# A change to a kernel

A Trainium2 kernel in Tile. Each change is traced through the code before it is run; then its result is given, and at the end why.

## The inputs

From the reference program:

~~~python
D_MODEL = 1024
BATCH = 1
SEQ = 512
DEPTH = 4
CHUNK = 64
QBLOCK = 128
ROPE_THETA = 10000.0
EPS = 1e-6
N_MIXERS = 3
N_A = (DEPTH + 2) // 3
N_B = (DEPTH + 1) // 3
N_C = DEPTH // 3
A_WIDTH = D_MODEL
CONV_WIDTH = 3
B_HEADS = 16
B_HEAD_DIM = 64
B_WIDTH = B_HEADS * B_HEAD_DIM
IDX_HEADS = 8
IDX_DIM = 64
IDX_ROPE_DIM = 32
TOPK_MAX = 256
B_IN_COLS = 4 * B_WIDTH + IDX_HEADS * IDX_DIM + IDX_DIM + IDX_HEADS
C_HEADS = 16
C_Q_LORA = 384
C_KV_LORA = 256
C_NOPE = 64
C_ROPE = 32
C_V = 64
C_QK = C_NOPE + C_ROPE
C_WIDTH = C_HEADS * C_V
C_IN_COLS = C_Q_LORA + C_KV_LORA + C_ROPE + C_WIDTH
DEPTH_2 = 1
CTX_LEN = 256
GRID_W = 64
NA_HEADS = 8
HEAD_DIM = 64
NA_WIDTH = NA_HEADS * HEAD_DIM
NA_WIN_ROWS = 8
NA_WIN_COLS = 16
GM_GROUPS = 8
GM_CHUNK = 128
GM_WIDTH = D_MODEL // 2
GM_GROUP_DIM = GM_WIDTH // GM_GROUPS
PEER_HEADS = 8
PEER_N_KEYS = 128
PEER_EXPERTS = PEER_N_KEYS * PEER_N_KEYS
PEER_TOPK = 16
PEER_QDIM = 256
PEER_HALF = PEER_QDIM // 2
PEER_BLOCK = 128
def setup_inputs(seed=0):
    out = dict(first_inputs(seed))
    for name, value in second_inputs(seed + 1).items():
        if name != "x":
            out[name + "_2"] = value
    return out
def setup_inputs(seed=0):
    import zlib
    import numpy as np
    out = dict(_drawn_inputs(seed))
    spreads = {}
    factors = {'a_conv_b': 2.838,
     'b_norm': 4.298,
     'b_q_norm': 8.0,
     'b_k_norm': 8.0,
     'c_norm': 8.0,
     'c_q_lat_norm': 8.0,
     'c_kv_lat_norm': 8.0,
     'c_q_norm': 8.0,
     'c_k_norm': 8.0,
     'ctx_2': 8.0,
     'c_ctx_2': 5.755,
     'ada_b_2': 4.896,
     'norm1_g_2': 28.963,
     'norm2_g_2': 200.0,
     'na_rpb_2': 200.0,
     'gm_ln_g_2': 200.0,
     'gm_bs_2': 64.0,
     'w_proj_a_2': 3.868,
     'final_g_2': 180.287,
     'peer_u_2': 2.773}
    for name, (base, spread) in spreads.items():
        noise = np.random.default_rng([zlib.crc32(name.encode()), seed]).standard_normal(out[name].shape)
        drawn = base * np.exp(spread * noise) if base else spread * noise
        out[name] = __import__('jax').numpy.asarray(drawn.astype(out[name].dtype))
    for name, factor in factors.items():
        out[name] = (out[name] * factor).astype(out[name].dtype)
    return out
~~~

## The kernel

This version passes the check below. Parts that the changes do not touch are left out, as marked.

~~~python
import numpy as np
from contextlib import ExitStack
import concourse.bacc as bacc
import concourse.bass as bass
import concourse.tile as tile
from concourse import bass_utils, mybir
from concourse._compat import with_exitstack
F32 = mybir.dt.float32
F32R = mybir.dt.float32r
I32 = mybir.dt.int32
U32 = mybir.dt.uint32
AF = mybir.ActivationFunctionType
OP = mybir.AluOpType
AX = mybir.AxisListType
PSUM = bass.MemoryType.PSUM
D = 1024
KD = 8
S = 512
# ... lines 19 to 25 stand in the diff
class Stream:
    def __init__(self, nc, pools, units, ahead_load, ahead_split):
        self.nc, (self.raw, self.hi, self.lo) = nc, pools
        self.units, self.pos, self.loaded, self.split = units, 0, 0, 0
        self.al, self.asp = ahead_load, ahead_split
        self.r, self.hl = {}, {}
    def pump(self):
        nc = self.nc
        while self.loaded < min(len(self.units), self.pos + self.al):
            key, ap = self.units[self.loaded]
            t = self.raw.tile([128, ap.shape[1]], F32, name="wraw")
            nc.sync.dma_start(t, ap)
            self.r[self.loaded] = t
            self.loaded += 1
            self._split(self.pos + self.asp)
        self._split(self.pos + self.asp)
    def _split(self, upto):
        nc = self.nc
        while self.split < min(self.loaded, upto):
            t = self.r.pop(self.split)
            n = t.shape[1]
            h = self.hi.tile([128, n], F32R, name="whi")
            nc.scalar.activation(h, t, AF.Copy)
            l = self.lo.tile([128, n], F32R, name="wlo")
            nc.vector.tensor_tensor(l, t, h.bitcast(F32), OP.subtract)
            self.hl[self.split] = (h, l)
            self.split += 1
    def next(self, key):
        assert self.units[self.pos][0] == key, (self.units[self.pos][0], key)
        self.pos += 1
        self.pump()
        return self.hl.pop(self.pos - 1)
@with_exitstack
def program(ctx, tc, A, out, upto=99, dbg=None):
    nc = tc.nc
    V, SC, G, PE = nc.vector, nc.scalar, nc.gpsimd, nc.tensor
    dbg = dbg or {}
    const = ctx.enter_context(tc.tile_pool(name="const", bufs=1))
    bigp = ctx.enter_context(tc.tile_pool(name="big", bufs=5))
    wraw = ctx.enter_context(tc.tile_pool(name="wraw", bufs=2))
    whi = ctx.enter_context(tc.tile_pool(name="whi", bufs=4))
    wlo = ctx.enter_context(tc.tile_pool(name="wlo", bufs=4))
    sm = ctx.enter_context(tc.tile_pool(name="sm", bufs=2))
    w2 = ctx.enter_context(tc.tile_pool(name="w2", bufs=8))
    psp = {n: ctx.enter_context(tc.tile_pool(name="ps" + n, bufs=b, space=PSUM)) for n, b in (("g", 3), ("a", 5))}
    dram = ctx.enter_context(tc.tile_pool(name="dram", bufs=1, space=bass.MemoryType.DRAM))
    def big(shape, dt, name):
        return bigp.tile(shape, dt, name=name, tag="big")
    def bank(shape=(128, S), pool="a"):
        return psp[pool].tile(list(shape), F32, name="bank" + pool, tag="bank" + pool)
    def gbank():
        return bank(pool="g")
    def tmp(shape, dt=F32, name="w2"):
        return w2.tile(shape, dt, name=name, tag="w2")
    ldp = ctx.enter_context(tc.tile_pool(name="ld", bufs=2))
    def loaded(src, shape=(128, S), pool=None):
        t = pool.tile(list(shape), F32, name="z") if pool else ldp.tile(list(shape), F32, name="ld", tag="ld")
        nc.sync.dma_start(t, src)
        return t
    units = []
    def plan(name, order=None):
        a = A[name]
        n = a.shape[0]
        for i in (order if order is not None else range(n)):
            units.append(((name, i), a[i]))
# ... lines 91 to 120 left out
    plan("p_u", list(range(AHEAD)))
    for i in range(128):
        plan("p_v", [i])
        if i + AHEAD < 128:
            plan("p_u", [i + AHEAD])
    W = Stream(nc, (wraw, whi, wlo), units, 4, 2)
# ... lines 127 to 134 left out
    accp = ctx.enter_context(tc.tile_pool(name="acc", bufs=1))
    def rsqrt(v, n, name):
        y = sm.tile([128, n], F32, name="rs_y" + name)
        t = sm.tile([128, n], F32, name="rs_t" + name)
        V.tensor_scalar(y.bitcast(I32), v.bitcast(I32), -0.5, 1597463007.0, OP.mult, OP.add)
        for _ in range(3):
# ... lines 141 to 145 left out
    class Normed:
        def __init__(self, gain, shift=None, n=S, tiles=None):
            self.gain, self.shift, self.n, self.tiles = gain, shift, n, tiles
            self.src = {}
            if shift is None:
                self.alloc()
        def alloc(self):
            self.h, self.l = self.tiles or (big([128, KD, self.n], F32R, "XH"), big([128, KD, self.n], F32R, "XL"))
        def add(self, k, x):
# ... lines 155 to 162 left out
            if self.shift is None:
                SC.activation(self.h[:, k, :], x, AF.Copy, scale=g)
                V.scalar_tensor_tensor(self.l[:, k, :], x, g, self.h[:, k, :].bitcast(F32), OP.mult, OP.subtract)
            else:
                self.src[k] = x
        def form(self, k):
# ... lines 169 to 171 left out
            V.scalar_tensor_tensor(a, self.src[k], self.gain[:, k:k + 1], self.row, OP.mult, OP.mult)
            b = self.shift[:, k:k + 1]
            SC.activation(self.h[:, k, :], a, AF.Identity, bias=b)
            V.scalar_tensor_tensor(self.l[:, k, :], a, b, self.h[:, k, :].bitcast(F32), OP.add, OP.subtract)
        def finish(self, row=True):
            nt = self.n // 128
            ps = bank()
# ... lines 179 to 181 left out
            V.tensor_scalar(v, ps[:, :nt], 1.0 / D, EPS, OP.mult, OP.add)
            self.r = rsqrt(v, nt, "n")
            if row:
                pr = bank()
                for t in range(nt):
                    PE.transpose(pr[:, t * 128:(t + 1) * 128], self.r[:, t:t + 1].to_broadcast([128, 128]), ident)
                self.row = accp.tile([128, self.n], F32, name="row", tag="acc")
                SC.activation(self.row, pr[:, :self.n], AF.Copy)
    def gemm_t(ps, w, xh, xl, kk, o=0):
        h, l = w
        for k in range(kk):
            a, b = (x[:, o + k * 128:o + (k + 1) * 128] for x in (h, l))
            PE.matmul(ps, a, xh[:, k, :], start=k == 0, stop=False)
            PE.matmul(ps, a, xl[:, k, :], start=False, stop=False)
            PE.matmul(ps, b, xh[:, k, :], start=False, stop=k == kk - 1)
    def split(src, h, l, scale=None):
        SC.activation(h, src, AF.Copy)
        V.tensor_tensor(l, src, h.bitcast(F32), OP.subtract)
    def short_conv(j, nrm, after, lp, src, dst, side=None, then=None):
# ... lines 201 to 203 left out
        OH = big([128, KD, S], F32R, "OH")
        OL = big([128, KD, S], F32R, "OL")
        for m in range(KD):
            ps = {}
            for i, part in enumerate(("z", "c", "h", "b")):
                w = W.next((f"a_in{j}", 4 * m + i))
                ps[part] = gbank()
                gemm_t(ps[part], w, nrm.h, nrm.l, KD)
# ... lines 212 to 219 left out
                elif part == "c":
                    c = tmp([128, S])
                    V.tensor_tensor(c, ps["c"], r2, OP.mult)
                elif part == "h":
# ... lines 224 to 226 left out
                    SC.activation(y, u[:, 2:], AF.Identity, scale=conv[:, j, 2, m:m + 1], bias=conv[:, j, 3, m:m + 1])
# ... lines 228 to 231 left out
                else:
                    o = tmp([128, S])
                    V.tensor_tensor(o, ps["b"], y, OP.mult)
                    split(o, OH[:, m, :], OL[:, m, :])
# ... lines 236 to 239 left out
        out_proj(f"a_out{j}", OH, OL, after, src, dst)
    def out_proj(name, oh, ol, after, src, dst, gate=None):
        for m in range(KD):
            w = W.next((name, m))
            xo = loaded(src[:, m, :])
            ps = gbank()
            gemm_t(ps, w, oh, ol, KD)
            x = xo if dst[1] else dst[0][:, m, :]
            if gate is None:
                V.tensor_tensor(x, ps, xo, OP.add)
            else:
                V.scalar_tensor_tensor(x, ps, gate[:, m:m + 1], xo, OP.mult, OP.add)
# ... lines 252 to 257 left out
    pos_i = const.tile([128, NT], I32, name="pos_i")
# ... lines 259 to 261 left out
    rows = const.tile([128, A["rows"].shape[1]], F32, name="rows")
    nc.sync.dma_start(rows, A["rows"].to_broadcast([128, A["rows"].shape[1]]))
    def row(name):
        o, n = ROWS[name]
        return rows[:, o:o + n]
# ... lines 267 to 272 left out
    for i, (turn, rad) in enumerate(((0.25, np.pi / 2), (0.0, 0.0))):
        n_ = tmp([128, NT, 48])
        V.tensor_scalar(n_, ang, float(1 / (2 * np.pi)), turn, OP.mult, OP.add)
        V.tensor_scalar(n_, n_, 12582912.0, 12582912.0, OP.add, OP.subtract)
# ... lines 277 to 284 left out
    def rope_tables(lp, half, lo, g=None, scale=1.0, name="", tiles=None):
        c, s = tiles or (lp.tile([128, NT, 2 * half], F32, name=name + x) for x in "cs")
        for a in range(2):
            d, o = slice(a * half, (a + 1) * half), slice((1 - a) * half, (2 - a) * half)
            sg = -1.0 if a == 0 else 1.0
            if g is None:
                V.tensor_scalar(c[:, :, d], trig[:, 0, :, lo:lo + half], scale, None, OP.mult)
                V.tensor_scalar(s[:, :, d], trig[:, 1, :, lo:lo + half], sg * scale, None, OP.mult)
            else:
                V.scalar_tensor_tensor(c[:, :, d], trig[:, 0, :, lo:lo + half], scale,
                                       g[:, None, d].to_broadcast([128, NT, half]), OP.mult, OP.mult)
                V.scalar_tensor_tensor(s[:, :, d], trig[:, 1, :, lo:lo + half], sg * scale,
                                       g[:, None, o].to_broadcast([128, NT, half]), OP.mult, OP.mult)
        return c, s
    def rope(x, c, s, half, nh, out=None):
# ... lines 300 to 302 left out
        V.tensor_tensor(a, x, c[:, None, :].to_broadcast([128, nh, 2 * half]), OP.mult)
        V.tensor_tensor(b[:, :, :half], x[:, :, half:], s[:, None, :half].to_broadcast([128, nh, half]), OP.mult)
        V.tensor_tensor(b[:, :, half:], x[:, :, :half], s[:, None, half:].to_broadcast([128, nh, half]), OP.mult)
        V.tensor_tensor(x if out is None else out, a, b, OP.add)
    def rope4(x, c, s, half, nh):
# ... lines 308 to 310 left out
        def bc(y):
            return y[:, :, None, :].to_broadcast([128, NT, nh, y.shape[2]])
# ... lines 313 to 316 left out
    def gemm_n(keys, c, kqs, xh, xl, evac, nt=NT):
        us = [W.next(k) for k in keys]
        blocks = [(h[:, q * c:(q + 1) * c], l[:, q * c:(q + 1) * c]) for (h, l), n in zip(us, kqs) for q in range(n)]
        for t in range(nt):
            ps = gbank()[:, :c]
            for k, (wh, wl) in enumerate(blocks):
                a, b = (x[:, k, t * 128:(t + 1) * 128] for x in (xh, xl))
                PE.matmul(ps, a, wh, start=k == 0, stop=False)
                PE.matmul(ps, a, wl, start=False, stop=False)
                PE.matmul(ps, b, wh, start=False, stop=k == len(blocks) - 1)
            evac(t, ps)
    def gemm_m(key, n, xh, xl, scale, out):
        h, l = W.next(key)
        ps = gbank()
# ... lines 331 to 336 left out
        SC.activation(x[:n], ps[:n], AF.Copy)
        p = bank()
# ... lines 339 to 342 left out
    def pair_t(src):
        p = bank()
        for t in range(NT):
            PE.transpose(p[:, t * 128:(t + 1) * 128], src(t), ident)
        h, l = tmp([128, S], F32R), tmp([128, S], F32R)
        split(p, h, l)
        return h, l
    def dots(o, q, k, qs, ks):
        PE.matmul(o, q[0][qs], k[0][ks], start=True, stop=False)
        PE.matmul(o, q[0][qs], k[1][ks], start=False, stop=False)
        PE.matmul(o, q[1][qs], k[0][ks], start=False, stop=True)
    class Fixed:
        def __init__(self, pool, name, tiles):
            self.pool, self.name, self.tiles, self.n = pool, name, tiles, 0
        def tile(self, shape, dt, name, bufs):
            if name != self.name:
                return self.pool.tile(shape, dt, name=name, bufs=bufs)
            self.n += 1
            return self.tiles[self.n % len(self.tiles)]
# ... lines 362 to 364 left out
    def softmax(lg, mask, p, rs, neg=True):
        mn = sm.tile([128, 1], F32, name="mn", bufs=8)
# ... lines 367 to 369 left out
        SC.activation(p, p, AF.Exp, scale=-1.0 if neg else 1.0, bias=mn, accum_out=rs)
    def causal_head(at, po, q, k, qs, masks, vh, vl, rs):
        P = []
        for t in range(NT):
            n = 128 * (t + 1)
            lg = bank()[:, :n]
            dots(lg, q, k, (qs, slice(t * 128, t * 128 + 128)), (qs, slice(0, n)))
            p = at.tile([128, n], F32, name=f"p{t}", bufs=2)
            softmax(lg, masks[t], p, rs[:, t:t + 1])
            P.append(p)
        for b in range(NT):
            n = 128 * (NT - b)
            pt = bank()[:, :n]
            for t in range(b, NT):
                PE.transpose(pt[:, (t - b) * 128:(t - b + 1) * 128], P[t][:, b * 128:(b + 1) * 128], ident)
            h, l = at.tile([128, n], F32R, name=f"ph{b}", bufs=2), at.tile([128, n], F32R, name=f"pl{b}", bufs=2)
            split(pt, h, l)
            o = po[:, b * 128:]
            PE.matmul(o, vh(b), h, start=b == 0, stop=False)
            PE.matmul(o, vh(b), l, start=False, stop=False)
            PE.matmul(o, vl(b), h, start=False, stop=b == NT - 1)
    def sums_inverse(rs):
        V.reciprocal(rs, rs)
        w = tmp([128, NT, 2, 64])
        V.tensor_copy(w, rs.rearrange("p a t -> p t a")[:, :, :, None].to_broadcast([128, NT, 2, 64]))
# ... lines 395 to 415 left out
    def dsa(nrm, after, lp, src, dst):
        cq, sq_ = rope_tables(lp, 32, 0, row("b_q"), -0.125, "rq")
        ck, sk = rope_tables(lp, 32, 0, row("b_k"), 1.0, "rk")
        QS = big([128, 4096], F32, "QS")
# ... lines 420 to 495 left out
        def attend(s_, q, k, v):
            for i in range(2):
# ... lines 498 to 501 left out
                for a in range(2):
                    po = bank()
                    causal_head(at, po, qt, kt, slice(64 * a, 64 * a + 64), masks, lambda b: v[i][:, 0, b],
                                lambda b: v[i][:, 1, b], rs[:, a])
                    gate_head(z, po, a)
                gate_pair(z, rs, OH, OL, 2 * s_ + i)
        at = Fixed(lp, "p3", [QS[:, :512], QS[:, 512:1024]])
# ... lines 509 to 514 left out
        OH = big([128, KD, S], F32R, "OH")
        OL = big([128, KD, S], F32R, "OL")
        for s_ in range(4):
            attend(s_, *done.pop(s_))
            if s_ < 2:
                done[s_ + 2] = project(s_ + 2)
        out_proj("b_out", OH, OL, after, src, dst)
    def mla(nrm, after, lp, src, dst):
        CH = big([128, 5, S], F32R, "CH")
        CL = big([128, 5, S], F32R, "CL")
# ... lines 525 to 530 left out
        lat_ps = bank()
        for i, (m0, m1) in enumerate(((0, 3), (3, 5))):
            acc = tmp([128, S])
            for m in range(m0, m1):
                w = W.next(("c_lat", m))
                ps = gbank()
                gemm_t(ps, w, nrm.h, nrm.l, KD)
                g = gains[:, 32 + m:33 + m]
                SC.activation(CH[:, m], ps, AF.Copy, scale=g)
                V.scalar_tensor_tensor(CL[:, m], ps, g, CH[:, m].bitcast(F32), OP.mult, OP.subtract)
# ... lines 541 to 551 left out
        for i, n in enumerate((384, 256)):
# ... lines 553 to 555 left out
        V.tensor_tensor(fac, rl.rearrange("p (a t) -> p a t", a=2), nrm.r[:, None, :].to_broadcast([128, 2, NT]), OP.mult)
        KR = lp.tile([128, NT, 32], F32, name="KR")
        kr2 = lp.tile([128, NT], F32, name="kr2")
        def ev_kr(t, ps):
            SC.activation(KR[:, t], ps, AF.Copy, scale=nrm.r[:, t:t + 1])
            q2 = sm.tile([128, 32], F32, name="krq")
            SC.activation(q2, KR[:, t], AF.Square, accum_out=kr2[:, t:t + 1])
            rope(KR[:, t, None, :], ck[:, t], sk[:, t], 16, 1)
        gemm_m(("c_kr", 0), 32, nrm.h, nrm.l, nrm.r, ev_kr)
        def project(g):
# ... lines 566 to 570 left out
            elif g == 3:
                v = [CH[:, 0:2], CL[:, 0:2]]
            else:
                v = [lp.tile([128, 2, S], F32R, name="mv2", bufs=2) for _ in range(2)]
            v = [x.rearrange("p a (t d) -> p a t d", t=NT) for x in v]
            ss = sm.tile([128, 2, NT, 4], F32, name="ssm")
            def ev_q(t, ps):
                q2 = tmp([128, 4, 96])
                for i in range(2):
                    SC.activation(Q[i][:, t].rearrange("p h d -> p (h d)"), ps[:, i * 192:(i + 1) * 192], AF.Copy,
                                  scale=fac[:, 0, t:t + 1])
                SC.activation(q2.rearrange("p h d -> p (h d)"), ps, AF.Square, scale=fac[:, 0, t:t + 1])
                V.tensor_reduce(ss[:, 0, t], q2, AX.X, OP.add)
            gemm_n([("c_uqa", g), ("c_uqb", g)], 384, (2, 1), CH[:, 0:3], CL[:, 0:3], ev_q)
            def ev_kv(t, ps):
# ... lines 586 to 588 left out
                SC.activation(q2, ps[:, :, :64], AF.Square, scale=f)
                V.tensor_reduce(ss[:, 1, t], q2, AX.X, OP.add)
                V.tensor_scalar(ss[:, 1, t], ss[:, 1, t], kr2[:, t:t + 1], None, OP.add)
                for i in range(2):
                    SC.activation(K[i][:, t, :, :64], ps[:, 2 * i:2 * i + 2, :64], AF.Copy, scale=f)
                    vh, vl = (v[i][:, j, t].rearrange("p (h d) -> p h d", d=64) for j in range(2))
                    p = ps[:, 2 * i:2 * i + 2, 64:]
                    SC.activation(vh, p, AF.Copy, scale=f)
                    V.scalar_tensor_tensor(vl, p, f, vh.bitcast(F32), OP.mult, OP.subtract)
# ... lines 598 to 601 left out
            for i in range(2):
                h2 = slice(2 * i, 2 * i + 2)
                def rb(a, n):
                    return r[:, a, :, h2, None].to_broadcast([128, NT, 2, n])
# ... lines 606 to 609 left out
                V.tensor_tensor(kn, kn, gg[:, None, None, :].to_broadcast([128, NT, 2, 64]), OP.mult)
                V.tensor_tensor(K[i][:, :, :, 64:], KR[:, :, None, :].to_broadcast([128, NT, 2, 32]), rb(1, 32), OP.mult)
            return Q, K, v
        def attend(g, Q, K, v):
            for i in range(2):
                z = loaded(sz[2 * g + i], pool=lp)
                rs = sm.tile([128, 2, NT], F32, name="rs")
                for a in range(2):
                    parts = []
                    for x in (Q[i], K[i]):
                        p = bank()
# ... lines 621 to 623 left out
                        split(p[:96], h[:96], l[:96])
                        parts.append((h, l))
                    po = bank()
                    causal_head(at, po, parts[0], parts[1], slice(0, 96), masks, lambda b: v[i][:, 0, b],
                                lambda b: v[i][:, 1, b], rs[:, a])
                    gate_head(z, po, a)
                gate_pair(z, rs, OH, OL, 2 * g + i)
        masks = {t: chunk_mask[:, S - 128 * (t + 1):] for t in range(NT)}
        QK = big([128, 4096], F32, "QK")
        at = Fixed(lp, "p3", [QK[:, 3072:3584], QK[:, 3584:]])
        sz = gates_out("c_z", nrm)
        OH = big([128, KD, S], F32R, "OH")
        OL = big([128, KD, S], F32R, "OL")
        done = {0: project(0), 1: project(1)}
        for g in range(4):
            attend(g, *done.pop(g))
            if g < 2:
                done[g + 2] = project(g + 2)
        out_proj("c_out", OH, OL, after, src, dst)
    ada = const.tile([128, 6, KD], F32, name="ada")
    adac = const.tile([128, 2, KD], F32, name="adac")
    def ada_part(lp, n):
        if n == 0:
            cbs = big([128, 2, D], F32, "cbs")
            for i, c in enumerate(("c", "c_ctx")):
                cb = cbs[:, i]
                nc.sync.dma_start(cb, A[c].to_broadcast([128, D]))
                SC.activation(cb, cb, AF.Silu)
                ada_part.cb[i] = cb
        w = lp.tile([128, D], F32, name="adaw", bufs=2)
# ... lines 654 to 663 left out
        if n == 47:
            V.tensor_tensor(ada, ada, adab, OP.add)
            V.tensor_tensor(adac, adac, adab[:, :2], OP.add)
            for i, (a, g) in enumerate(((ada[:, 1], 0), (adac[:, 1], 0), (ada[:, 4], 1))):
# ... lines 668 to 672 left out
    def ctx_norm():
        raw = big([128, KD, 256], F32, "ctx")
        nc.sync.dma_start(raw, A["ctxT"])
        HC = big([128, 2, KD, 256], F32R, "HC")
# ... lines 677 to 683 left out
    def second(nrm, after, lp, src, dst):
        nrm.finish()
        for k in range(KD):
            nrm.form(k)
            nc.sync.dma_start(src[:, k, :], nrm.src[k])
        hc = ctx_norm()
        bs = sm.tile([128, 8], F32, name="gbs")
        nc.sync.dma_start(bs, A["gm_bs"])
        lng = loaded(A["gm_ln"].to_broadcast([128, 512]))
        UV = big([128, 2, NT, 512], F32, "UV")
        stats = sm.tile([128, NT, 2, 6], F32, name="bn", bufs=1)
        def ev_u(c):
            def evac(t, ps):
                SC.activation(UV[:, 0, t, c * 256:(c + 1) * 256], ps, AF.Gelu_apprx_tanh)
            return evac
        def ev_v(c):
            def evac(t, ps):
                v = UV[:, 1, t, c * 256:(c + 1) * 256]
                SC.activation(v, ps, AF.Gelu_apprx_tanh)
                V.bn_stats(stats[:, t, c], v)
                if c:
# ... lines 705 to 709 left out
                    V.tensor_scalar(v, v, mv[:, 0:1], r, OP.subtract, OP.mult)
# ... lines 711 to 716 left out
        def gmlp():
            ws = []
            for a in range(2):
                w, h, l = loaded(A["gm_ws"][:, a * 512:(a + 1) * 512]), tmp([128, 512], F32R), tmp([128, 512], F32R)
                split(w, h, l)
                for g in range(4):
                    ws.append((h[:, g * 128:(g + 1) * 128], l[:, g * 128:(g + 1) * 128]))
            for g in range(8):
                gs = slice(g * 64, (g + 1) * 64)
                h, l = tmp([128, NT, 64], F32R), tmp([128, NT, 64], F32R)
                split(UV[:, 1, :, gs], h, l)
                ps = bank([128, NT, 64])
# ... lines 729 to 731 left out
                V.scalar_tensor_tensor(UV[:, 0, :, gs], ps, bs[:, g:g + 1], UV[:, 0, :, gs], OP.add, OP.mult)
                if g % 2:
                    m = g // 2
                    p = bank()
                    for t in range(NT):
                        PE.transpose(p[:, t * 128:(t + 1) * 128], UV[:, 0, t, m * 128:(m + 1) * 128], ident)
                    split(p, YS[1][:, 0, m], YS[1][:, 1, m])
        YS = {1: big([128, 2, NT, S], F32R, "YB")}
        def project(m):
            KK, VV, QQ = (lp.tile([128, 2, S], F32R, name=n, bufs=2) for n in ("kk", "vv", "qq"))
            CK, CV = (lp.tile([128, 2, 256], F32R, name=n, bufs=2) for n in ("nck", "ncv"))
            w = W.next(("w_k", m))
            pc = gbank()
            gemm_t(pc[:, :256], w, hc.h, hc.l, KD)
            split(pc[:, :256], CK[:, 0], CK[:, 1])
            ps = gbank()
            gemm_t(ps, w, nrm.h, nrm.l, KD)
            x = cols_first(ps)
            for lo, n, to in ((56, 8, 0), (0, 56, 64)):
                h, l = (KK[:, i, to:to + 8 * n].rearrange("p (c r) -> p c r", r=8) for i in range(2))
                split(x[:, lo:lo + n], h, l)
            w = W.next(("w_v", m))
            pc = gbank()
            gemm_t(pc[:, :256], w, hc.h, hc.l, KD)
            vt = tmp([128, 256])
            SC.activation(vt, pc[:, :256], AF.Copy)
            p = bank()
            for b in range(2):
                PE.transpose(p[:, b * 128:(b + 1) * 128], vt[:, b * 128:(b + 1) * 128], ident)
            split(p[:, :256], CV[:, 0], CV[:, 1])
            ps = gbank()
            gemm_t(ps, w, nrm.h, nrm.l, KD)
            x = cols_first(ps)
            vt = tmp([128, S])
            for lo, n, to in ((56, 8, 0), (0, 56, 64)):
                SC.activation(vt[:, to:to + 8 * n].rearrange("p (c r) -> p c r", r=8), x[:, lo:lo + n], AF.Copy)
            p = bank()
            for b in range(NT):
                PE.transpose(p[:, b * 128:(b + 1) * 128], vt[:, b * 128:(b + 1) * 128], ident)
            split(p, VV[:, 0], VV[:, 1])
            w = W.next(("w_q", m))
            ps = gbank()
            gemm_t(ps, w, nrm.h, nrm.l, KD)
            x = cols_first(ps)
            h, l = (QQ[:, i].rearrange("p (c r) -> p c r", r=8) for i in range(2))
            SC.activation(h, x, AF.Copy, scale=0.125)
            V.scalar_tensor_tensor(l, x, 0.125, h.bitcast(F32), OP.mult, OP.subtract)
            return [(x[:, 0], x[:, 1]) for x in (QQ, KK, VV, CK, CV)]
        bias = [lp.tile([128, S], F32, name=f"bias{i}") for i in range(2)]
        for b in bias:
            V.memset(b[:, :256], 0.0)
        count = [0]
        def attend(m, QQ, KK, VV, CK, CV):
            rs = sm.tile([128, 2, NT], F32, name="rs")
            y = tmp([128, S])
            for a in range(2):
                hd = 2 * m + a
                pp = slice(64 * a, 64 * a + 64)
                P = []
                for cb in range(NT):
                    bt = bias[count[0] % 2]
                    count[0] += 1
                    nc.sync.dma_start(bt[:, 256:], A["na_bias"][hd * 4 + cb])
                    lg = bank()
                    qs = (pp, slice(cb * 128, cb * 128 + 128))
                    dots(lg[:, :256], QQ, CK, qs, (pp, slice(0, 256)))
                    if cb < 3:
                        dots(lg[:, 256:], QQ, KK, qs, (pp, slice(cb * 128, cb * 128 + 256)))
                    else:
                        dots(lg[:, 256:384], QQ, KK, qs, (pp, slice(384, 512)))
                        dots(lg[:, 384:], QQ, KK, qs, (pp, slice(0, 128)))
                    p = tmp([128, S])
                    softmax(lg, bt, p, rs[:, a, cb:cb + 1], neg=False)
                    P.append(p)
                po = bank()
                parts = []
                for j in range(4):
                    pt = bank()
# ... lines 810 to 812 left out
                    elif j == 2:
# ... lines 814 to 818 left out
                    for i, (cb, c) in enumerate(cols):
                        PE.transpose(pt[:, i * 128:(i + 1) * 128], P[cb][:, c:c + 128], ident)
                    h, l = (lp.tile([128, S], F32R, name=f"np{x}", bufs=3) for x in "hl")
                    split(pt, h, l)
                    for n, (vv, b, _, o, c) in enumerate(use):
                        vh, vl = (x[:, b * 128:(b + 1) * 128] for x in vv)
                        o, c = slice(*o), slice(*c)
                        PE.matmul(po[:, o], vh, h[:, c], start=j == 0, stop=False)
                        PE.matmul(po[:, o], vh, l[:, c], start=False, stop=False)
                        PE.matmul(po[:, o], vl, h[:, c], start=False, stop=j == 3 and n == len(use) - 1)
                SC.activation(y[pp], po[pp], AF.Copy)
            V.tensor_tensor(y, y, sums_inverse(rs), OP.mult)
            split(y.rearrange("p (c r) -> p c r", r=8), cols_first(YS[0][:, 0, m]), cols_first(YS[0][:, 1, m]))
        done = project(0)
        gmlp()
        YS[0] = big([128, 2, NT, S], F32R, "YA")
        for m in range(NT):
            nxt = project(m + 1) if m < 3 else None
            attend(m, *done)
            done = nxt
        sg = dram.tile([2, KD, 128, S], F32, name="sg")
        for n in range(16):
            w = W.next(("w_gates", n))
            ps = gbank()
            gemm_t(ps, w, nrm.h, nrm.l, KD)
            s_ = tmp([128, S])
            SC.activation(s_, ps, AF.Sigmoid)
            nc.sync.dma_start(sg[n // 8, n % 8], s_)
        MH = big([128, KD, S], F32R, "MH")
        ML = big([128, KD, S], F32R, "ML")
        for m in range(KD):
            w = W.next(("w_p", m))
            t_ = []
            for i in range(2):
                s_ = loaded(sg[i, m])
                ps = gbank()
                gemm_t(ps, w, YS[i][:, 0], YS[i][:, 1], NT, 512 * i)
                V.tensor_tensor(s_, ps, s_, OP.mult)
                t_.append(s_)
            V.tensor_tensor(t_[0], t_[0], t_[1], OP.add)
            split(t_[0], MH[:, m], ML[:, m])
        out_proj("w_out", MH, ML, after, src, dst, gate=ada[:, 2])
    def peer(nrm, lp):
        nrm.finish()
# ... lines 863 to 874 stand in the diff
            ps = gbank()
            gemm_t(ps, w, nrm.h, nrm.l, KD)
            qh, ql = tmp([128, S], F32R), tmp([128, S], F32R)
            split(ps, qh, ql)
            kh, kl = W.next(("p_keys", m))
            sc = bank([128, NT, 128])
            for t in range(NT):
                ts = slice(t * 128, t * 128 + 128)
                PE.matmul(sc[:, t], qh[:, ts], kh, start=True, stop=False)
                PE.matmul(sc[:, t], qh[:, ts], kl, start=False, stop=False)
                PE.matmul(sc[:, t], ql[:, ts], kh, start=False, stop=True)
            x = tmp([128, NT, 128])
            SC.activation(x, sc, AF.Copy)
            for t in range(NT):
                v, n = val[:, t, m // 2, m % 2], ix[:, t, m // 2, m % 2]
                V.max(v[:, :8], x[:, t])
                V.max_index(n[:, :8], v[:, :8], x[:, t])
# ... lines 892 to 898 stand in the diff
                for k in range(4):
# ... lines 900 to 957 stand in the diff
            for q in range(4):
# ... lines 959 to 1040 stand in the diff
            p = bank([128, 512])
            for k in range(4):
                PE.transpose(p[:, k * 128:(k + 1) * 128], ada[:, 5, 4 * a + k:4 * a + k + 1].to_broadcast([128, 128]), ident)
            SC.activation(rw[:, 0, a * 512:(a + 1) * 512], p, AF.Copy)
        for t in (3, 0, 1, 2):
            y = big([128, 2, D], F32, "y")
# ... lines 1047 to 1053 stand in the diff
            SC.activation(y[:, 1], y[:, 0], AF.Square, accum_out=ss)
            V.tensor_scalar(ss, ss, 1.0 / D, EPS, OP.mult, OP.add)
            r = rsqrt(ss, 1, "b")
            V.scalar_tensor_tensor(y[:, 1], y[:, 0], r, rw[:, 1], OP.mult, OP.mult)
            nc.sync.dma_start(out[0, t * 128:(t + 1) * 128], y[:, 1])
    def last_conv(nrm, after, lp, src, dst):
        short_conv(1, nrm, after, lp, src, dst, lambda m: [ada_part(lp, 6 * m + i) for i in range(6)])
    xd = {0: A["xT"]}
    for l in (1, 2, 3, 4):
        xd[l] = dram.tile([128, KD, S], F32, name=f"xd{l}")
    nrm = Normed(gain(0))
    W.pump()
    for k in range(KD):
        nrm.add(k, loaded(A["xT"][:, k, :]))
    layers = [lambda *a: short_conv(0, *a), dsa, mla, last_conv, second]
    for l in range(min(upto, 5)):
        after = Normed(gain(l + 1)) if l < 3 else None
        if l == 3:
            after = Normed(modg[:, 0], ada[:, 0])
        if l == 4:
            after = Normed(modg[:, 2], ada[:, 3])
        if l + 1 == upto and dbg:
            dst = (list(dbg.values())[0], True)
        elif l < 3:
            dst = (xd[l + 1], True)
        else:
            dst = (big([128, KD, S], F32, "X"), False)
        with tc.tile_pool(name=f"layer{l}", bufs=1) as lp:
            layers[l](nrm, after, lp, xd[l], dst)
        nrm = after
    if upto > 5:
        with tc.tile_pool(name="layer5", bufs=1) as lp:
            peer(nrm, lp)
def rope_inv():
    return np.concatenate([(10000.0 ** (-np.arange(h, dtype=np.float64) / h)).astype(np.float32) for h in (32, 16)])
def na_bias(rpb):
    b = np.full((8, 4, 128, 256), -1e30, np.float32)
    for cb in range(4):
# ... lines 1092 to 1105 left out
def prepare(i):
    f = {k: np.asarray(v) for k, v in i.items()}
    def cols(v):
        return np.ascontiguousarray(v.reshape(-1, 128).T)
# ... lines 1110 to 1113 left out
    A = {}
    A["xT"] = np.ascontiguousarray(f["x"][0].T.reshape(KD, 128, S).transpose(1, 0, 2))
# ... lines 1116 to 1126 left out
    A["rows"] = np.concatenate([v for _, v in rws])[None]
    A["pos"] = np.ascontiguousarray(f["positions"][0].reshape(NT, 128).T)
# ... lines 1129 to 1149 left out
    A["ada_w"] = np.ascontiguousarray(f["ada_w_2"][0].T).reshape(48, 128, D)
    A["ada_b"] = cols(f["ada_b_2"][0]).reshape(128, 6, KD)
    A["ctxT"] = np.ascontiguousarray(f["ctx_2"][0].T.reshape(KD, 128, 256).transpose(1, 0, 2))
# ... lines 1153 to 1159 left out
    A["gm_bs"] = np.ascontiguousarray(f["gm_bs_2"][0].T)
    A["na_bias"] = na_bias(f["na_rpb_2"][0])
    A["iota"] = np.arange(128, dtype=np.float32)[None]
# ... lines 1163 to 1165 left out
    A["p_urows"] = u
    A["p_u"] = np.ascontiguousarray(u.reshape(128, 128, KD, 128).transpose(0, 3, 2, 1)).reshape(128, 128, D)
    A["p_v"] = f["peer_v_2"][0].reshape(128, 128, D)
# ... lines 1169 to 1175 left out
def kernel(**inputs):
# ... lines 1177 to 1182 left out
    out = nc.dram_tensor("out_0_dram", (1, S, D), F32, kind="ExternalOutput").ap()
# ... lines 1184 to 1188 left out
~~~

## The check

Each version is built for the chip and then run in the instruction-level simulator with its race detector on. The run must end, and the outputs must be finite and agree with the reference within bounds. A version can fail by a data race, a semaphore race, a deadlock, NaN or inf, wrong values, a read of memory that it has not written, or a refusal by the build. The simulator fills memory that was never written with NaN and refuses most reads of bytes that still belong to an earlier tile. Tile gives a tile its slot at its first write; tiles of one tag take their slots in the order in which the code first writes them, while other ready work may be reordered; a deadlock over slots is found when the kernel is built.

## Change 1, to the kernel above

~~~diff
--- before.py
+++ after.py
@@ -19,7 +19,8 @@
 NT = 4
 EPS = 1e-6
 BIG = 1e38
-AHEAD = 20
+AHEAD = 24
+SGB = 10
 TD = 3
 ND = TD * 128
 CAND = [(a, 16 // (a + 1)) for a in range(8)]
@@ -863,12 +864,12 @@
         for k in range(KD):
             nrm.form(k)
         x4 = dram.tile([NT, 128, D], F32, name="x4")
-        gsp = dram.tile([ND // 32, 128, 128 * 32], F32, name="gsp")
+        gsp = dram.tile([32, 128, ND // 32, 128], F32, name="gsp")
         identr = lp.tile([128, 128], F32R, name="identr")
         V.tensor_copy(identr, ident)
         iota = lp.tile([128, 128], F32, name="iota")
         nc.sync.dma_start(iota, A["iota"].to_broadcast([128, 128]))
-        vi = lp.tile([128, 2, NT, 8, 2, 16], F32, name="vi")
+        vi = lp.tile([128, 2, NT, 8, 2, 16], F32, name="vi", tag="vi")
         val, ix = vi[:, 0], vi[:, 1].bitcast(U32)
         for m in range(16):
             w = W.next(("p_wq", m))
@@ -892,7 +893,62 @@
                 V.match_replace(x[:, t], v[:, :8], x[:, t], -3.0e38)
                 V.max(v[:, 8:], x[:, t])
                 V.max_index(n[:, 8:], v[:, 8:], x[:, t])
-        for t in range(NT):
+        idx = lp.tile([128, 128], I32, name="idx")
+        gate = lp.tile([128, 128], F32, name="gate")
+        ei = lp.tile([128, 128], I32, name="ei")
+        cs, cm, ce = (lp.tile([128, 8, 56], F32, name=f"cand{i}") for i in range(3))
+        for x, pad in ((cs, -3.3e38), (ce, 0.0)):
+            V.memset(x[:, :, 50:], pad)
+        rk = lp.tile([128, 8, 56], U32, name="rk")
+        bs, be = (lp.tile([128, 8, 16], F32, name=f"best{i}") for i in range(2))
+        def choose(t):
+            g = gate if t >= TD else lp.tile([128, 128], F32, name="g")
+            def candidates():
+                ixf = tmp([128, 8, 2, 16])
+                V.tensor_copy(ixf, ix[:, t])
+                V.tensor_scalar(ixf[:, :, 0], ixf[:, :, 0], 128.0, 15.0 * 16384 + 1, OP.mult, OP.add)
+                for src, o in ((val[:, t], cs), (ixf, ce)):
+                    at = 0
+                    for a, n in CAND:
+                        V.tensor_tensor(o[:, :, at:at + n], src[:, :, 0, a:a + 1].to_broadcast([128, 8, n]), src[:, :, 1, :n], OP.add)
+                        at += n
+                    V.tensor_tensor(o[:, :, at:at + 8], src[:, :, 0, 8:], src[:, :, 1, 0:1].to_broadcast([128, 8, 8]), OP.add)
+            def pick(h):
+                V.max(bs[:, h, :8], cs[:, h])
+                V.match_replace(cm[:, h], bs[:, h, :8], cs[:, h], -3.2e38)
+                V.max(bs[:, h, 8:], cm[:, h])
+                V.match_replace(cm[:, h], bs[:, h, 8:], cm[:, h], -3.2e38)
+                for c in range(0, 56, 8):
+                    V.max_index(rk[:, h, c:c + 8], cs[:, h, c:c + 8], bs[:, h])
+            def weigh():
+                gv = g.rearrange("p (h k) -> p h k", k=16)
+                V.tensor_tensor(gv, bs, bs[:, :, 0:1].to_broadcast([128, 8, 16]), OP.subtract)
+                SC.activation(g, g, AF.Exp)
+                z = lp.tile([128, 8], F32, name="gz")
+                V.tensor_reduce(z, gv, AX.X, OP.add)
+                V.reciprocal(z, z)
+                V.tensor_tensor(gv, gv, z[:, :, None].to_broadcast([128, 8, 16]), OP.mult)
+            def keys():
+                V.scalar_tensor_tensor(rk.bitcast(F32), rk, -16384.0, ce, OP.mult, OP.add)
+                V.scalar_tensor_tensor(cm, cm, -3.2e38, rk.bitcast(F32), OP.is_equal, OP.mult)
+            def order(h):
+                V.max(be[:, h, :8], cm[:, h])
+                V.match_replace(cm[:, h], be[:, h, :8], cm[:, h], -1.0)
+                V.max(be[:, h, 8:], cm[:, h])
+            def ids():
+                V.tensor_scalar(ei, be.rearrange("p h k -> p (h k)"), -1.0, None, OP.add)
+            def each(f):
+                return [lambda h=h: f(h) for h in range(8)]
+            return g, [candidates] + each(pick) + [keys, weigh] + each(order) + [ids]
+        sg = {}
+        def s_part():
+            i = len(sg)
+            w = W.next(("p_u", i))
+            ps = bank([128, ND])
+            gemm_t(ps, w, nrm.h[:, :, :ND], nrm.l[:, :, :ND], KD)
+            sg[i] = sgb[:, i % AHEAD] if i % AHEAD < SGB else lp.tile([128, ND], F32, name="sg", bufs=AHEAD - SGB)
+            SC.activation(sg[i], ps, AF.Gelu_apprx_tanh)
+        def residual(t):
             for a in range(2):
                 xn = tmp([128, 512])
                 p = bank([128, 512])
@@ -900,58 +956,14 @@
                     PE.transpose(p[:, k * 128:(k + 1) * 128], nrm.src[4 * a + k][:, t * 128:(t + 1) * 128], ident)
                 SC.activation(xn, p, AF.Copy)
                 nc.sync.dma_start(x4[t, :, a * 512:(a + 1) * 512], xn)
-        idx = lp.tile([128, 128], I32, name="idx")
-        gate = lp.tile([128, 128], F32, name="gate")
-        def choose(t):
-            ixf = tmp([128, 8, 2, 16])
-            V.tensor_copy(ixf, ix[:, t])
-            V.tensor_scalar(ixf[:, :, 0], ixf[:, :, 0], 128.0, None, OP.mult)
-            c = {}
-            for src, eng in ((val[:, t], V), (ixf, V)):
-                o = tmp([128, 8, 50])
-                at = 0
-                for a, n in CAND:
-                    eng.tensor_tensor(o[:, :, at:at + n], src[:, :, 0, a:a + 1].to_broadcast([128, 8, n]), src[:, :, 1, :n], OP.add)
-                    at += n
-                eng.tensor_tensor(o[:, :, at:], src[:, :, 0, 8:], src[:, :, 1, 0:1].to_broadcast([128, 8, 8]), OP.add)
-                c[len(c)] = o
-            cs, ce = c[0], c[1]
-            bs = lp.tile([128, 8, 16], F32, name="bs", bufs=2)
-            bp = lp.tile([128, 8, 16], U32, name="bp", bufs=2)
-            for h in range(8):
-                V.max(bs[:, h, :8], cs[:, h])
-                V.max_index(bp[:, h, :8], bs[:, h, :8], cs[:, h])
-                V.match_replace(cs[:, h], bs[:, h, :8], cs[:, h], -3.0e38)
-                V.max(bs[:, h, 8:], cs[:, h])
-                V.max_index(bp[:, h, 8:], bs[:, h, 8:], cs[:, h])
-            pf = lp.tile([128, 128], F32, name="pf", bufs=2)
-            V.tensor_copy(pf, bp.rearrange("p h k -> p (h k)"))
-            E = lp.tile([128, 128], F32, name="E", bufs=2)
-            for h in range(8):
-                for k in range(16):
-                    n = h * 16 + k
-                    j = lp.tile([128, 50], F32, name="junk50", bufs=2)
-                    V.scalar_tensor_tensor(j, iota[:, :50], pf[:, n:n + 1], ce[:, h], OP.is_equal, OP.mult,
-                                           accum_out=E[:, n:n + 1])
-            g = gate if t >= TD else lp.tile([128, 128], F32, name="g", bufs=2)
-            gv = g.rearrange("p (h k) -> p h k", k=16)
-            V.tensor_tensor(gv, bs, bs[:, :, 0:1].to_broadcast([128, 8, 16]), OP.subtract)
-            SC.activation(g, g, AF.Exp)
-            z = lp.tile([128, 8], F32, name="gz", bufs=2)
-            V.tensor_reduce(z, gv, AX.X, OP.add)
-            V.reciprocal(z, z)
-            V.tensor_tensor(gv, gv, z[:, :, None].to_broadcast([128, 8, 16]), OP.mult)
-            return E, g
-        def gates(t):
-            E, g = choose(t)
-            ei = lp.tile([128, 128], I32, name="ei", bufs=2)
-            V.tensor_copy(ei, E)
-            V.tensor_scalar(ei, ei, 7, None, OP.logical_shift_right)
-            fi = lp.tile([128, 128], F32, name="fi", bufs=2)
-            V.tensor_copy(fi, ei)
-            V.scalar_tensor_tensor(E, fi, -128.0, E, OP.mult, OP.add)
+        def one_hots(t, g, steps):
+            nf = tmp([128, 2, 128])
+            ni = tmp([128, 2, 128], I32)
+            V.tensor_scalar(ni[:, 0], ei, 7, 127, OP.logical_shift_right, OP.bitwise_and)
+            V.tensor_scalar(ni[:, 1], ei, 127, None, OP.bitwise_and)
+            V.tensor_copy(nf, ni)
             p = bank([128, 3, 128])
-            for a, x in enumerate((E, fi, g)):
+            for a, x in enumerate((nf[:, 1], g, nf[:, 0])):
                 PE.transpose(p[:, a], x, ident)
             T = tmp([128, 3, 128])
             SC.activation(T, p, AF.Copy)
@@ -959,82 +971,110 @@
                 st = big([128, 128, 32], F32, "stage")
                 for r in range(8):
                     t0 = q * 32 + r * 4
-                    oj = tmp([128, 4, 128])
-                    V.tensor_tensor(oj, iota[:, None, :].to_broadcast([128, 4, 128]),
-                                    T[:, 0, t0:t0 + 4, None].to_broadcast([128, 4, 128]), OP.is_equal)
-                    oi = tmp([128, 4, 128])
+                    oj, oi = tmp([128, 4, 128]), tmp([128, 4, 128])
+                    for a in range(4):
+                        j, w, i = (T[:, c, t0 + a:t0 + a + 1] for c in range(3))
+                        V.tensor_scalar(oj[:, a], iota, j, w, OP.is_equal, OP.mult)
+                        if r not in (1, 4, 6):
+                            continue
+                        SC.activation(oi[:, a], iota, AF.Abs, scale=-1.0, bias=i)
+                    if r not in (1, 4, 6):
+                        V.tensor_tensor(oi, iota[:, None, :].to_broadcast([128, 4, 128]),
+                                        T[:, 2, t0:t0 + 4, None].to_broadcast([128, 4, 128]), OP.is_equal)
+                    else:
+                        SC.activation(oi, oi, AF.Relu, scale=-1.0, bias=1.0)
                     ps = bank([128, 4, 128])
                     for a in range(4):
-                        V.tensor_scalar(oi[:, a], iota, T[:, 1, t0 + a:t0 + a + 1], T[:, 2, t0 + a:t0 + a + 1], OP.is_equal, OP.mult)
                         PE.matmul(ps[:, a], oj[:, a], oi[:, a], start=True, stop=True)
                     SC.activation(st[:, :, r * 4:r * 4 + 4].rearrange("p i t -> p t i"), ps, AF.Copy)
-                nc.sync.dma_start(gsp[4 * t + q], st.rearrange("p i t -> p (i t)"))
+                    if steps and r % 2:
+                        steps.pop(0)()
+                    if r == 3 or r == 7 and q == 1:
+                        s_part()
+                nc.sync.dma_start(gsp[:, :, 4 * t + q].rearrange("c p x -> p c x"), st.rearrange("p (c i) t -> p c (i t)", i=4))
+            for f in steps:
+                f()
+        g, steps = choose(0)
+        for n, f in enumerate(steps):
+            f()
+            if n % 3 == 0 and n < 12:
+                residual(n // 3)
+            if n == 12:
+                sgb = big([128, SGB, ND], F32, "sgb")
+            if n >= 12:
+                s_part()
         for t in range(TD):
-            gates(t)
-        sg = {}
-        def s_part(i):
-            w = W.next(("p_u", i))
-            ps = bank([128, ND])
-            gemm_t(ps, w, nrm.h[:, :, :ND], nrm.l[:, :, :ND], KD)
-            sg[i] = lp.tile([128, ND], F32, name="sg", bufs=AHEAD)
-            SC.activation(sg[i], ps, AF.Gelu_apprx_tanh)
-        for i in range(AHEAD):
-            s_part(i)
-        E, _ = choose(TD)
-        V.tensor_copy(idx, E)
-        hn = lp.tile([128, 2, D], F32, name="hn")
+            nxt = choose(t + 1) if t < TD - 1 else (None, [])
+            one_hots(t, g, nxt[1])
+            g = nxt[0]
+        while len(sg) < AHEAD:
+            s_part()
+        _, steps = choose(TD)
+        hn = lp.tile([128, D], F32, name="hn")
         for a in range(2):
             p = bank([128, 512])
             for k in range(4):
                 o = p[:, k * 128:(k + 1) * 128]
                 PE.matmul(o, nrm.h[:, 4 * a + k, ND:], identr, start=True, stop=False)
                 PE.matmul(o, nrm.l[:, 4 * a + k, ND:], identr, start=False, stop=True)
-            SC.activation(hn[:, 0, a * 512:(a + 1) * 512], p, AF.Copy)
-        gat = big([128, 4, D], F32, "gat")
+            SC.activation(hn[:, a * 512:(a + 1) * 512], p, AF.Copy)
         act = lp.tile([128, 128], F32, name="act")
-        def fetch(name, n):
-            u = gat[:, fetch.n % 4]
-            fetch.n += 1
-            G.indirect_dma_start(out=u, out_offset=None, in_=A[name].rearrange("a b d -> (a b) d") if name == "p_v" else A[name],
+        def gather_step(n, u):
+            name = "p_urows" if n < 128 else "p_v"
+            rows = A[name].rearrange("a b d -> (a b) d") if n >= 128 else A[name]
+            n %= 128
+            G.indirect_dma_start(out=u, out_offset=None, in_=rows,
                                  in_offset=bass.IndirectOffsetOnAxis(ap=idx[:, n:n + 1], axis=0))
-            return u
-        fetch.n = 0
-        def gather_step(n):
-            if n < 128:
-                u = fetch("p_urows", n)
-                V.tensor_tensor_reduce(u, u, hn[:, 0], 1.0, 0.0, OP.mult, OP.add, act[:, n:n + 1])
+            a = act[:, n:n + 1]
+            if name == "p_urows":
+                V.tensor_tensor_reduce(u, u, hn, 1.0, 0.0, OP.mult, OP.add, a)
                 if n == 127:
                     SC.activation(act, act, AF.Gelu_apprx_tanh)
                     V.tensor_tensor(act, act, gate, OP.mult)
+            elif n == 0:
+                V.tensor_scalar(ysum, u, a, None, OP.mult)
             else:
-                n -= 128
-                v = fetch("p_v", n)
-                if n == 0:
-                    V.tensor_scalar(hn[:, 1], v, act[:, n:n + 1], None, OP.mult)
-                else:
-                    V.scalar_tensor_tensor(hn[:, 1], v, act[:, n:n + 1], hn[:, 1], OP.mult, OP.add)
+                V.scalar_tensor_tensor(ysum, u, a, ysum, OP.mult, OP.add)
         po = [[gbank() if b + 2 * a < 3 else bank() for b in range(2)] for a in range(TD)]
-        gr = None
+        def value_part(a, i, wh, wl, w):
+            for b in range(2):
+                ts, ds = slice(a * 128, a * 128 + 128), slice(b * 512, b * 512 + 512)
+                PE.matmul(po[a][b], wh[:, ts], w[0][:, ds], start=i == 0, stop=False)
+                PE.matmul(po[a][b], wh[:, ts], w[1][:, ds], start=False, stop=False)
+                PE.matmul(po[a][b], wl[:, ts], w[0][:, ds], start=False, stop=i == 127)
+        step, held, pace = 0, [], 256 / (118 - AHEAD / 2)
         for i in range(128):
-            if i % 8 == 0:
-                gr = big([128, ND // 32, 8, 32], F32, "gr")
-                nc.sync.dma_start(gr.rearrange("p g i t -> p g (i t)"),
-                                  gsp[:, :, i * 32:(i + 8) * 32].rearrange("g p x -> p g x"))
-            wt = tmp([128, ND // 32, 32])
-            V.tensor_tensor(wt, sg.pop(i).rearrange("p (g t) -> p g t", t=32), gr[:, :, i % 8], OP.mult)
-            wh, wl = tmp([128, ND], F32R), tmp([128, ND], F32R)
-            split(wt.rearrange("p g t -> p (g t)"), wh, wl)
-            vh, vl = W.next(("p_v", i))
-            for a in range(TD):
-                for b in range(2):
-                    ts, ds = slice(a * 128, a * 128 + 128), slice(b * 512, b * 512 + 512)
-                    PE.matmul(po[a][b], wh[:, ts], vh[:, ds], start=i == 0, stop=False)
-                    PE.matmul(po[a][b], wh[:, ts], vl[:, ds], start=False, stop=False)
-                    PE.matmul(po[a][b], wl[:, ts], vh[:, ds], start=False, stop=i == 127)
+            if i % 4 == 0:
+                gr = lp.tile([128, ND // 32, 4, 32], F32, name="gr", bufs=2)
+                nc.sync.dma_start(gr, gsp[i // 4].rearrange("p g (i t) -> p g i t", t=32))
+            it = big([128, 4096], F32, "it")
+            wt, wh, wl = it[:, 3 * D:3 * D + ND], tmp([128, ND], F32R), tmp([128, ND], F32R)
+            V.tensor_tensor(wt.rearrange("p (g t) -> p g t", t=32), sg[i].rearrange("p (g t) -> p g t", t=32),
+                            gr[:, :, i % 4], OP.mult)
+            split(wt, wh, wl)
+            w = W.next(("p_v", i))
+            if i < 125:
+                for a in range(TD):
+                    value_part(a, i, wh, wl, w)
+            else:
+                held.append((i, wh, wl, w))
             if i + AHEAD < 128:
-                s_part(i + AHEAD)
-            gather_step(2 * i)
-            gather_step(2 * i + 1)
+                s_part()
+            if steps:
+                for f in steps[:2]:
+                    f()
+                steps = steps[2:]
+                if not steps:
+                    V.tensor_scalar(idx, ei, 16383, None, OP.bitwise_and)
+                    ysum = lp.tile([128, D], F32, name="ysum", tag="vi")
+            else:
+                for k in range(3):
+                    if step < 256 and step < pace * (i - 8 - max(0, i - 127 + AHEAD) / 2):
+                        gather_step(step, it[:, k * D:(k + 1) * D])
+                        step += 1
+        for a in range(TD):
+            for x in held:
+                value_part(a, *x)
         rw = big([128, 2, D], F32, "rw")
         nc.sync.dma_start(rw[:, 1], A["final_g"].to_broadcast([128, D]))
         for a in range(2):
@@ -1047,7 +1087,7 @@
             nc.sync.dma_start(y[:, 0], x4[t])
             for b in range(2):
                 ds = slice(b * 512, b * 512 + 512)
-                src = po[t][b] if t < TD else hn[:, 1, ds]
+                src = po[t][b] if t < TD else ysum[:, ds]
                 V.tensor_tensor(y[:, 1, ds], src, rw[:, 0, ds], OP.mult)
             V.tensor_tensor(y[:, 0], y[:, 0], y[:, 1], OP.add)
             ss = sm.tile([128, 1], F32, name="fs")
~~~

### Trace

1. Hunks in order.
   - Constants: AHEAD 20→24, SGB=10.
   - `gsp` becomes [32,128,12,128]; `vi` gets tag "vi".
   - New single tiles: `idx, gate, ei, cs, cm, ce, rk, bs, be`. `choose` is rewritten as a list of steps.
   - `s_part` moves earlier and writes `sgb` (tag "big") or `sg` (14 slots). The x4 code becomes `residual`.
   - `one_hots` replaces `gates`: weights move to `oj`, and ScalarE forms some of `oi`.
   - `hn` shrinks and `gat` goes. Gathers land in `it` (tag "big"), and `ysum` takes tag "vi".
   - `gr` moves to `lp`, the last three value parts are held, and the last hunk reads `ysum`.

2. Candidate arithmetic. The CAND counts are 16+8+5+4+3+2+2+2 = 42, plus 8 = 50, so `x[:, :, 50:]` holds 6 pads written by memset. All 56 columns of `cs` and `ce` are written before `pick`. `match_replace(cm[:, h], ..., cs[:, h], ...)` writes all of `cm[:, h]`, and the seven `max_index` calls fill `rk`. `be` gets both halves in `order`. No unwritten read here.

3. Is the sort by key right? `max_index(rk[..c:c+8], cs[..c:c+8], bs[:, h])` looks up each candidate in the 16 sorted values and gives its rank. `ce` carries id + 15·16384 + 1, so `rk * -16384 + ce` is (15−rank)·16384 + id + 1, at most 262144. That is below 2^24, where VectorE page figures put fp32 exactness in the Trainium skill ("VectorE: DVE Perf Modes").
   - A candidate without a match may carry 0xFFFFFFFF, giving about −7e13. That is finite, and the mask `(cm is_equal -3.2e38)` multiplies it to zero. The printed lines do not show the not-found value; any uint32 is finite here.
   - Pads hold −3.3e38, which is not −3.2e38, so they are masked too.
   - With a tie, two candidates may share a rank. Their keys then differ by id, the following rank still sorts below, and the two gates are equal. `match_replace` marks only the 16 chosen, so descending keys line up with `bs`.

4. Decoding. `ei = be - 1` is (15−rank)·16384 + id. `(ei >> 7) & 127` gives the first key and `ei & 127` the second; `idx = ei & 16383` gives the id. Ops are integer on I32 with an I32 output. The old `ids` arithmetic gives the same numbers.

5. One-hots. T is (j, w, i). `oj = (iota==j)*w`. For r in (1,4,6), `Abs(-iota+i)` then `Relu(1-x)` is 1 at equality and 0 for any other integer. Otherwise `is_equal` over `T[:, 2, ...]`. The product has j on the partition and i in the column, with the weight on one side only, as the old code had on the other. `oj` and `oi` are filled for all four `a` before the matmuls.

6. Do the overlapped steps overwrite what `one_hots(t)` still needs? `ei` is read into `ni` and `g` is transposed before any `steps.pop`. The new `g` has one slot and is first written in `weigh`, after those transposes in code order, so the old tile's release is reachable. `bs`, `be` and `cm` are ordinary tracked tiles. There are 1+8+2+8+1 = 20 steps: 16 popped (4 odd r × 4 q), 4 at the end.

7. Count of `s_part`. The first loop calls at n = 12..19: 8. Each `one_hots` calls 4 (r==3) + 1 (r==7 and q==1) = 5, so 15. The total is 23, and the while loop adds one: 24. Keys run p_u 0..23, then p_v i, p_u i+24, which matches `plan` since it uses AHEAD. `residual` runs at n = 0,3,6,9, all four.

8. Slot reuse of sg. `s_part` at trip i writes index i+24, whose `% AHEAD` is that of i. `sg[i]` was read a few lines earlier in the trip by `wt`. Indices 10..23 take 14 `lp` slots in rotation, so the same pairing holds. Tile orders the `sgb` overwrite after the read.

9. The five "big" slots. X, XH, XL, `sgb`, and one `stage` fill five; X ends with `residual(3)` and the forms, freeing a second `stage`. In the value loop XH, XL and `sgb` leave two for `it`. `it` i+2 waits for readers of `it` i, which depend only on earlier trips. XH and XL end at trip 103; `rw` and `y` come after `sgb`'s last read at i=127 (127%24 = 7). No cycle found.

10. gsp layout. Store: `gsp[:, :, 4t+q]` as p,c,x is [128,32,128], and `st` as p,c,(i t) with i=4 is [128,32,128]. Load: `gsp[i//4]` is [128,12,128], viewed [128,12,4,32]. At i=125, block 31, column 1, which is first key 125. With 16 engines at 8 partitions × 32 runs each, descriptors are far below the 65,535 limit. Tile orders the load after the stores.

11. Gathers. Steps of `choose(3)` go two per trip, i = 0..9; `idx` and `ysum` appear at i=9, and gathers start at i=10. Pace is 256/106 = 2.415. At i=10 the bound is 4.8, so 3 are done; at i=14 the bound is 14.5 and 15 are done; at i=103, 229.4 → 230. At i=126 the bound is 106.5·2.415 = 257, so all 256 finish. Slices k·D..(k+1)·D stay below `wt` at 3D..3D+384. `vi` was last read by `candidates` in trip 0, so `ysum` takes its slot cleanly; step 128 writes it whole before accumulation.

12. Held parts. Trips 125..127 hold 6 tmp slots of 8 and three `whi`/`wlo` pairs of 4; at 125 the split ahead covers 126 and 127 only, with 124 released. Each po bank gets start at i=0 and stop at i=127 in order. PSUM: three g banks, three a banks for po, two left for `s_part`.

13. Space. `lp` before is about 57,296 bytes, after about 57,888 (sg 30720→21504, gr +12288, hn −4096, candidates +7168, duplicates gone). Growth is about 0.6 KB; the const total is in lines left out, so the full sum cannot be formed.

14. Forecast. No fault was met. The riskiest access is `max_index` with an 8-wide slice as keys against a 16-wide list; its unmatched results are closed by the `is_equal` mask. `ysum` on `vi`'s slot is closed by `vi`'s last read in trip 0, ahead of `ysum`'s first write. Remaining doubt is a little space and the immediate `bias=1.0`. A pass is expected.

Verdict before the run: it passes the check (chance of passing: 78 in 100).

### Result

The version passed the check.

## Why change 1 passed

A near version deadlocked:

~~~text
DeadlockException: Deadlock detected!
Tile sg_19961 (needed by I-19962, InstActivation from kernel.py::944) is waiting for a slot of tag 'sg' (without tag= or offset=, a tile's tag is its name) of pool 'layer5' (bufs=15); all of that tag's slots are held by sg_17480, sg_17645, sg_17812, sg_17977, sg_18189, sg_18300, sg_18413, sg_18524, sg_18639, sg_18804, sg_18971, sg_19136, sg_19316, sg_19417, sg_19520.
Tile banka_20094 (needed by I-20095, InstMatmult from kernel.py::195) is waiting for a slot of tag 'banka' (without tag= or offset=, a tile's tag is its name) of pool 'psa' (bufs=5); all of that tag's slots are held by banka_19897, banka_19898, banka_19899, banka_19936, banka_20023.
[cut]
~~~

From that version to this one (the hunks that bear on the fault; 9 others are left out):

~~~diff
--- before.py
+++ after.py
@@ -20,5 +20,5 @@
 EPS = 1e-6
 BIG = 1e38
-AHEAD = 25
+AHEAD = 24
 SGB = 10
 TD = 3
@@ -941,5 +947,5 @@
             ps = bank([128, ND])
             gemm_t(ps, w, nrm.h[:, :, :ND], nrm.l[:, :, :ND], KD)
-            sg[i] = sgb[:, i] if i < SGB else lp.tile([128, ND], F32, name="sg", bufs=AHEAD - SGB)
+            sg[i] = sgb[:, i % AHEAD] if i % AHEAD < SGB else lp.tile([128, ND], F32, name="sg", bufs=AHEAD - SGB)
             SC.activation(sg[i], ps, AF.Gelu_apprx_tanh)
         def residual(t):
~~~

The place most easily broken is reuse of the `sg` buffers. Trip i reads `sg[i]` into `wt`, then `s_part()` makes index i+24. `sgb[:, i % AHEAD] if i % AHEAD < SGB` sends that index to the buffer class just read: index 24 goes to `sgb[:, 0]`, read in trip 0, and index 34 takes the slot of index 10, read in trip 10.

The near version tested `i < SGB`, so index 25, made in trip 0, asked the 15-slot `sg` tag. Indices 10 to 24 held it, and the first of them is read in trip 10. The message fits: `sg_19961` waits and exactly 15 tiles hold the tag. Three `psa` banks belong to `po`; the two remaining banks likely hold scores of indices 25 and 26, so `banka_20094` waits. The Stream issues p_u and p_v units in one order through four `whi` slots, so trip 10 is likely cut off behind those p_u units.

The deciding rule, in code and message: when all of its tag's slots are held, a tile waits until a holder of its tag is released, and the build deadlocks if the read that would free that holder is blocked behind the wait. AHEAD falling from 25 to 24 does not cure it; 24 with `i < SGB` would wait likewise (not run). No program was built, so nothing reaches a chip.

The trace in hindsight. The forecast was right. Step 8 decided it: it paired `sg[i]`, read first, with index i+24, whose `% AHEAD` is equal; the near version did not choose the buffer by that remainder. Step 12's count of two spare `psa` banks matches the message. Step 1 calls `idx` and `gate` new, though the diff only moves them up, and step 4 gives the old code an `ids` that exists only in the new one; neither bears on the forecast. The counts recompute: 42+8 candidates, 20 steps, 24 early `s_part` calls, pace 2.415, 57,296 and 57,888 bytes. Step 3's not-found value of `max_index` and its handling of ties were guesses; step 13's full space total rests on left-out lines. The pass settles, for the simulator, the space, `bias=1.0` and the unmatched ranks on these inputs; ties remain open.

To carry over. When a rolling set of buffers is split between a fixed tile and a rotating tag, check that each new index returns to the buffer of the index just read, also after the first round, and that a shared weight stream cannot block the read that would free it.
